# A change to a kernel

A Trainium2 kernel in Tile. Each change is traced through the code before it is run; then its result is given, and at the end why.

## The inputs

From the reference program:

~~~python
D_MODEL = 2048
BATCH = 1
SEQ = 256
DEPTH = 1
POOL_WIDTH = D_MODEL // 2
POOL_WINDOWS = (2, 4, 8, 16)
POOL_GROUPS = len(POOL_WINDOWS)
POOL_GROUP_DIM = POOL_WIDTH // POOL_GROUPS
SB_HEAD_DIM = 128
SB_HEADS = (D_MODEL // 2) // SB_HEAD_DIM
SB_WIDTH = SB_HEADS * SB_HEAD_DIM
N_BRANCHES = 2
IN_WIDTH = POOL_WIDTH + 3 * SB_WIDTH + N_BRANCHES * D_MODEL
D_FF = 4 * D_MODEL
Q_BLOCK = 128
N_MOD = 6
EPS = 1e-6
ATTN_WIDTH = D_MODEL // 2
ATTN_HEAD_DIM = 128
ATTN_HEADS = ATTN_WIDTH // ATTN_HEAD_DIM
DILATED_BRANCHES = ((128, 1), (512, 4), (2048, 16))
ROPE_THETA = 500000.0
ROPE_DIM = ATTN_HEAD_DIM // 4
HG_WIDTH = D_MODEL - ATTN_WIDTH
HG_EXPAND = 128
HG_HEADS = HG_WIDTH // HG_EXPAND
HG_CHUNK = 64
MIX_WIDTH = ATTN_WIDTH + HG_WIDTH
IN_COLS = 3 * ATTN_WIDTH + 4 * HG_WIDTH
D_FF_2 = 4 * D_MODEL
_drawn_inputs = setup_inputs
def setup_inputs(seed=0):
    out = dict(first_inputs(seed))
    for name, value in second_inputs(seed + 1).items():
        if name != "x":
            out[name + "_2"] = value
    return out
def setup_inputs(seed=0):
    import zlib
    import numpy as np
    out = dict(_drawn_inputs(seed))
    spreads = {}
    factors = {'norm1_w': 5.295,
     'q_norm_w': 8.0,
     'k_norm_w': 8.0,
     'pool_scale': 3.775,
     'norm1_w_2': 4.807,
     'q_norm_w_2': 8.0,
     'k_norm_w_2': 8.0,
     'attn_out_norm_w_2': 36.458,
     'hg_lb_logits_2': 8.0,
     'hg_norm_w_2': 8.0,
     'norm2_w_2': 11.031,
     'norm2_w': 3.852}
    for name, (base, spread) in spreads.items():
        noise = np.random.default_rng([zlib.crc32(name.encode()), seed]).standard_normal(out[name].shape)
        drawn = base * np.exp(spread * noise) if base else spread * noise
        out[name] = __import__('jax').numpy.asarray(drawn.astype(out[name].dtype))
    for name, factor in factors.items():
        out[name] = (out[name] * factor).astype(out[name].dtype)
    return out
~~~

## The kernel

This version passes the check below. Parts that the changes do not touch are left out, as marked.

~~~python
import math
from contextlib import ExitStack
import numpy as np
import concourse.bass as bass
import concourse.tile as tile
from concourse import mybir
F32 = mybir.dt.float32
F32R = mybir.dt.float32r
BF16 = mybir.dt.bfloat16
I32 = mybir.dt.int32
U8 = mybir.dt.uint8
AF = mybir.ActivationFunctionType
ALU = mybir.AluOpType
AX = mybir.AxisListType
PSUM = bass.MemoryType.PSUM
P = 128
D = 2048
S = 256
KD = D // P
NH = 8
EPS = 1e-6
NEG = -1.0e30
WINDOWS = (2, 4, 8, 16)
TWO_PI = (6.28125, float(np.float32(127 * 2.0 ** -16)),
          float(np.float32(2 * math.pi - 6.28125 - 127 * 2.0 ** -16)))
RAWB = 4
HLB = 4
LOOK = 3
ADAB = 2
_PK = {}
# ... lines 31 to 37 left out
NPK = _n
class Seg:
    def __init__(self, lhs, ks, end=None, tag="acc", end_tt=None, tail=2):
        self.lhs, self.ks, self.end, self.tag, self.end_tt = lhs, list(ks), end, tag, end_tt
        self.tail = tail if end_tt else 0
        self.acc = None
        self.left = [len(self.ks)] * 2
def lag(n):
    for _ in range(n):
        yield
class Net:
    def __init__(self, ctx, tc, A):
        self.ctx, self.tc, self.nc, self.A = ctx, tc, tc.nc, A
        mk = lambda name, bufs, **kw: ctx.enter_context(tc.tile_pool(name=name, bufs=bufs, **kw))
        self.fix = mk("fix", 1)
        self.rawp = mk("rawp", RAWB)
# ... lines 54 to 56 left out
        self.t2p = mk("t2p", 4)
# ... lines 58 to 60 left out
        self.fix.tile([P, 96], F32, tag="pad0", name="pad")
# ... lines 62 to 73 left out
        self.raw = {}
# ... lines 75 to 77 left out
    def phase(self, **pools):
        self.scope.close()
        for name, bufs in pools.items():
            setattr(self, name, self.scope.enter_context(self.tc.tile_pool(name=name, bufs=bufs)))
    def pk(self, name, j=0, n=None):
        c, w = _PK[name]
        return self.pkt[:, c + j:c + j + (w if n is None else n)]
    def t2(self, shape=(P, 512), dt=F32, name="t2"):
        return self.t2p.tile(list(shape), dt, tag="t2", name=name)
    def ms(self, shape=(P, 512), dt=F32):
        return self.psp.tile(list(shape), dt, tag="ms", name="ms")
    def tables(self, which):
        if self.set_now != which:
            self.set_now = which
            self.nc.scalar.preload_act_table_set(
                {"exp": "natural_log_exp_and_others", "sig": "sigmoid_and_others", "silu": "silu_and_others"}[which])
    def at(self, sub, f):
        self.pre_pe.setdefault(sub, []).append(f)
    def spawn(self, gen):
        self.side.append(gen)
    def add_block(self, src, units):
        b = self.nblk
        self.nblk += 1
        self.queue.append(("w", b, src))
        self.subs.append((b, 0, units[:2]))
        self.subs.append((b, 1, units[2:]))
        return 2 * b
    def add_seg(self, srcs, seg):
        first = len(self.subs)
        for i, src in enumerate(srcs):
            self.add_block(src, [(seg, k) for k in seg.ks[4 * i:4 * i + 4]])
        return first
    def add_pair(self, srcs, a, b):
        first = len(self.subs)
        for i, src in enumerate(srcs):
            self.add_block(src, [(g, g.ks[2 * i + j]) for g in (a, b) for j in range(2)])
        return first
    def add_ada(self, item):
        self.queue.append(("a", item[1:], item[0]))
    def add_call(self, f):
        self.queue.append(("f", f, None))
    def pump(self):
        while self.q_dma < len(self.queue):
            kind, what, src = self.queue[self.q_dma]
            if kind == "w":
                if what - self.prepped // 2 >= RAWB:
                    return
                t = self.rawp.tile([P, 4, 512], F32, tag="raw", name="raw")
                self.nc.sync.dma_start(out=t, in_=src)
                self.raw[what] = t
            elif kind == "a":
                if len(self.ada_dma) - self.ada_done >= ADAB:
                    return
                t = self.adap.tile([P, D], F32, tag="ada", name="ada")
                self.nc.sync.dma_start(out=t, in_=src)
                self.ada_dma.append(t)
            self.q_dma += 1
    def ada_product(self, j, mod, cb):
        t = self.ada_dma[self.ada_done]
        self.nc.vector.tensor_tensor_reduce(
            out=t, in0=t, in1=cb(), scale=1.0, scalar=0.0, op0=ALU.mult, op1=ALU.add,
            accum_out=mod[:, j:j + 1])
        self.ada_dma[self.ada_done] = None
        self.ada_done += 1
    def prep_hi(self):
        b, half, _ = self.subs[self.split]
        if half == 0:
            while True:
                kind, what, _ = self.queue[self.q_use]
                self.q_use += 1
# ... lines 148 to 150 left out
                if kind == "a":
                    self.ada_product(*what)
                    self.pump()
                else:
                    what()
        raw = self.raw[b]
        hi = self.hlp.tile([P, 2, 512], F32R, tag="hi", name="hi")
        src = raw[:, 2 * half:2 * half + 2, :]
        self.nc.scalar.copy(hi, src)
        self.hl[self.split] = hi, src
        self.split += 1
    def prep_lo(self):
        hi, src = self.hl[self.prepped]
        lo = self.hlp.tile([P, 2, 512], F32R, tag="lo", name="lo")
        self.nc.vector.tensor_tensor(out=lo, in0=src, in1=hi.bitcast(F32), op=ALU.subtract)
        self.hl[self.prepped] = (hi, lo)
        b, half, _ = self.subs[self.prepped]
        self.prepped += 1
        if half:
            del self.raw[b]
        self.pump()
    def prep_to(self, n):
        while self.prepped < min(n, len(self.subs)):
            if self.split == self.prepped:
                self.prep_hi()
            self.prep_lo()
    def interleave(self, plan):
        where = {}
        for first, step, items in plan:
            for i, it in enumerate(items):
                where.setdefault(first + int(i * step), []).append(it)
        q = self.queue
        self.queue = []
        for e in q:
            if e[0] == "w":
                for it in where.pop(e[1], ()):
                    (self.add_call if callable(it) else self.add_ada)(it)
            self.queue.append(e)
        assert not where
    def step(self):
        for g in list(self.side):
            try:
                next(g)
            except StopIteration:
                self.side.remove(g)
    def run(self):
        self.pump()
        s, n = 0, len(self.subs)
        while s < n:
            seg, norm, m = self.subs[s][2][0][0], self.fresh.get(s), 1
            t, nxt = seg.tail, None
            if norm:
                m = 4
            elif t and seg.left[0] == 2 * t and all(u[0] is seg for i in range(t) for u in self.subs[s + i][2]):
# ... lines 205 to 208 left out
            if m == 1:
                self.step()
            if norm:
                self.prep_to(s + 3)
                norm.stats(1)
            self.prep_to(s + 1 + LOOK)
            todo = []
# ... lines 216 to 218 left out
            if m == 1:
                self.unit(*todo[0][0])
                self.step()
                self.unit(*todo[0][1])
            else:
                for tt in range(2):
                    for i in range(m):
                        self.step()
                        if norm:
                            norm.between(tt, i)
                        if nxt and (tt, i) == (1, 3):
                            nxt.head(0)
                            self.prep_hi()
                            self.pre_end.append(self.prep_hi)
                        for u in todo[i]:
                            self.unit(*u, (tt,))
                        if tt and (norm or nxt and i < 2):
                            self.prep_to(s + m + 1 + i)
            s += m
        while self.side:
            self.step()
    def unit(self, seg, k, hi, lo, tts=(0, 1)):
        if seg.acc is None:
            seg.acc = [self.psp.tile([P, 512], F32, tag=seg.tag, name="acc") for _ in range(2)]
        for tt in tts:
# ... lines 244 to 247 left out
            a = seg.acc[tt]
            self.nc.tensor.matmul(a, xh, hi, start=first, stop=False)
            self.nc.tensor.matmul(a, xh, lo, start=False, stop=False)
            self.nc.tensor.matmul(a, xl, hi, start=False, stop=last)
            if last and seg.end_tt:
                while self.pre_end:
# ... lines 254 to 257 left out
    def act_tiles(self):
        tiles = {}
        def get(i):
            if i not in tiles:
                tiles[i] = self.actp.tile([P, 4, 2, S], F32R, tag="act", name="act")
            return tiles[i]
        return get, self.lhs_of(get)
    def lhs_of(self, get):
        return lambda k, part, tt: get(k // 4)[:, k % 4, part, tt * P:(tt + 1) * P]
    def rstd(self, ss, n, d, out=None):
        nc = self.nc
        w = self.fix.tile([P, 4, n], F32, tag=f"rstd{n}", name="rstd", bufs=2)
        v, r, q, u = (w[:, i, :] for i in range(4))
        self.tables("exp")
        nc.scalar.activation(u, ss, AF.Ln, scale=1.0 / d, bias=self.eps)
        nc.vector.tensor_scalar(out=v, in0=ss, scalar1=1.0 / d, scalar2=EPS, op0=ALU.mult, op1=ALU.add)
        nc.scalar.activation(r, u, AF.Exp, scale=-0.5)
        nc.vector.scalar_tensor_tensor(out=q, in0=r, scalar=-0.5, in1=r, op0=ALU.mult, op1=ALU.mult)
        nc.vector.tensor_tensor(out=q, in0=q, in1=v, op=ALU.mult)
        out = r if out is None else out
        nc.vector.scalar_tensor_tensor(out=out, in0=q, scalar=1.5, in1=r, op0=ALU.add, op1=ALU.mult)
        return out
    def split_to(self, src, dst):
        nc = self.nc
        ps = self.ms([P, 4, P])
        for i in range(4):
            nc.tensor.transpose(ps[:, i, :], src[:, i * P:(i + 1) * P], self.ident)
        nc.scalar.copy(dst[:, :, 0, :], ps)
        nc.vector.tensor_tensor(out=dst[:, :, 1, :], in0=ps, in1=dst[:, :, 0, :].bitcast(F32), op=ALU.subtract)
    def gate_rows(self, col, dst):
        nc = self.nc
        yield from lag(3)
        ps = self.ms([16, P])
        nc.tensor.transpose(ps, col, self.ident)
        row = self.t2([16, P], name="grow")
        nc.scalar.copy(row, ps)
        gd = self.dramp.tile([16, P], F32, tag="gd", name="gd")
        nc.sync.dma_start(out=gd, in_=row)
        yield from lag(3)
        nc.sync.dma_start(out=dst, in_=gd.rearrange("a b -> (a b)").partition_broadcast(P))
    def mod_cols(self, mod, b, j0, name):
        t = self.fix.tile([P, 16], F32, tag="modc", name=name, bufs=4)
        self.nc.vector.tensor_tensor(out=t, in0=mod[:, j0:j0 + 16], in1=self.pk(b, j0, 16), op=ALU.add)
        return t
    def load_c2(self):
        assert self.ada_done == 96
        self.cb = self.fix.tile([P, D], F32, tag="cb", name="cb2")
        self.nc.sync.dma_start(out=self.cb, in_=self.A["c_2"].partition_broadcast(P))
    def silu_c2(self):
        self.tables("silu")
        self.nc.scalar.activation(self.cb, self.cb, AF.Silu)
    def modulate(self, src, dst, a, b):
        nc = self.nc
        h = self.t2([P, S], name="hm")
        nc.scalar.activation(dst[:, 0, :], src, AF.Identity, bias=b, scale=a)
        nc.vector.tensor_scalar(out=h, in0=src, scalar1=a, scalar2=b, op0=ALU.mult, op1=ALU.add)
        nc.vector.tensor_tensor(out=dst[:, 1, :], in0=h, in1=dst[:, 0, :].bitcast(F32), op=ALU.subtract)
    def residual(self, g, a, tt, gate, norm=None):
        nc = self.nc
        x = self.x[:, tt, g * 512:(g + 1) * 512]
        t = self.t2(name="res")
        if norm and g == 3:
            self.tables("exp")
        nc.vector.tensor_tensor(out=t, in0=a, in1=gate[:, g * 512:(g + 1) * 512], op=ALU.mult)
        nc.vector.tensor_tensor(out=x, in0=x, in1=t, op=ALU.add)
        if norm:
            nc.scalar.activation(t, x, AF.Square, accum_out=norm.ss[:, tt, g:g + 1])
            if g == 3 and tt == 0:
                norm.stats(0)
    def ffn(self, w1p, w1, w2, norm, mod, b, ada_base, next_norm=None, out=None):
        nc = self.nc
        first = len(self.subs)
        norm.attach(first)
        st = {}
        def pools():
            self.phase(fp=4, ffp=1)
        self.at(first, pools)
        def ff1_end(ft, g):
            def end(acc):
                f = ft[g] = self.fp.tile([P, 4, 2, S], F32R, tag="f", name="f")
                rs = []
                for tt in range(2):
                    r = self.t2(name="relu")
                    nc.scalar.activation(r, acc[tt], AF.Relu)
                    nc.scalar.activation(r, r, AF.Square)
                    rs.append(r)
                def go():
                    yield from lag(2)
                    for tt in range(2):
                        self.split_to(rs[tt], f[:, :, :, tt * P:(tt + 1) * P])
                self.spawn(go())
            return end
        def make_gate():
            assert self.ada_done >= ada_base + 96
            st["gate"] = self.ffp.tile([P, D], F32, tag="gate", name="gate2")
            col = self.mod_cols(mod, b, 80, "gate2c")
            yield
            yield from self.gate_rows(col, st["gate"])
        def early(g, c):
            def end(acc):
                if "sum" not in st:
                    st["sum"] = self.ffp.tile([P, 2, D], F32, tag="sum", name="fsum")
                cs = slice(g * 512, (g + 1) * 512)
                for tt in range(2):
                    d = st["sum"][:, tt, cs]
                    if c == 0:
                        nc.scalar.copy(d, acc[tt])
                    else:
                        nc.vector.tensor_tensor(out=d, in0=acc[tt], in1=d, op=ALU.add)
                if c == 2:
                    def go():
                        for tt in range(2):
                            yield from lag(2)
                            d, x = st["sum"][:, tt, cs], self.x[:, tt, cs]
                            nc.vector.tensor_tensor(out=d, in0=d, in1=st["gate"][:, cs], op=ALU.mult)
                            nc.vector.tensor_tensor(out=x, in0=x, in1=d, op=ALU.add)
                    self.spawn(go())
            return end
        def late(g):
            def end_tt(a, tt):
                self.residual(g, a, tt, st["gate"], next_norm)
                if out is not None:
                    cs = slice(g * 512, (g + 1) * 512)
                    nc.sync.dma_start(out=out[tt, :, cs], in_=self.x[:, tt, cs])
            return end_tt
        for c in range(4):
            ft = {}
            segs = [Seg(norm.lhs, range(16), ff1_end(ft, g)) for g in range(4)]
            if c == 0:
                self.add_pair([w1p[i] for i in range(8)], *segs[:2])
            else:
                for g in range(2):
                    self.add_seg([w1[4 * c + g, i] for i in range(4)], segs[g])
            for g in (2, 3):
                self.add_seg([w1[4 * c + g, i] for i in range(4)], segs[g])
            if c == 2:
                self.at(len(self.subs) - 24, lambda: self.spawn(make_gate()))
            f_lhs = self.lhs_of(lambda i, ft=ft: ft[i])
            for g in range(4):
                seg = Seg(f_lhs, range(16), early(g, c)) if c < 3 else Seg(f_lhs, range(16), end_tt=late(g), tail=4 if next_norm and g == 3 else 2)
                self.add_seg([w2[c, g, i] for i in range(4)], seg)
    def setup(self):
        nc, fix, A = self.nc, self.fix, self.A
        row = self.mixp.tile([1, 2 * D], F32, tag="B", name="crow")
        nc.sync.dma_start(out=row[:, 0:D], in_=A["c"].unsqueeze(0))
        nc.vector.memset(row[:, D:D + P], 1.0)
        self.cb = fix.tile([P, D], F32, tag="cb", name="cb")
# ... lines 405 to 408 left out
        for i in range(4):
            ps = self.ms()
            nc.tensor.matmul(ps, row[:, D:D + P], row[:, i * 512:(i + 1) * 512], start=True, stop=True)
            self.cbps.append(ps)
        self.x = fix.tile([P, 2, D], F32, tag="x", name="x0")
        for tt in range(2):
            nc.sync.dma_start(out=self.x[:, tt, :], in_=A["x"][tt])
        self.pkt = fix.tile([P, NPK], F32, tag="pk", name="pkt")
        fix.tile([P, 72], F32, tag="pad1", name="pad")
        self.cst = fix.tile([P, 2, P], F32, tag="cst", name="cst")
        nc.sync.dma_start(out=self.cst, in_=A["cst"])
        nc.sync.dma_start(out=self.pkt, in_=A["pk"])
        self.mask = self.t2([P, P], name="mask")
        nc.sync.dma_start(out=self.mask, in_=A["mask"])
        self.ident, self.tri = (self.cst[:, i, :] for i in range(2))
        one = fix.tile([P, 1], F32, tag="one", name="one")
        nc.vector.memset(one, 1.0)
        self.ones = one.to_broadcast([P, P])
        self.eps = fix.tile([P, 1], F32, tag="eps", name="eps")
        nc.vector.memset(self.eps, EPS)
        self.mod1 = fix.tile([P, 96], F32, tag="mod1", name="mod1")
        self.mod2 = fix.tile([P, 96], F32, tag="mod2", name="mod2")
    def setup2(self):
        nc, fix = self.nc, self.fix
        self.mb16 = fix.tile([P, 2, P], BF16, tag="mb16", name="mb16")
        nc.vector.tensor_copy(self.mb16[:, 0, :], self.mask)
        nc.vector.tensor_copy(self.mb16[:, 1, :], self.ident)
        self.wq = fix.tile([P, 4], F32, tag="wq", name="wq")
        sc = 1.0 / math.sqrt(128.0)
        for i, (n, f) in enumerate((("q_norm_w", sc), ("k_norm_w", 1.0), ("q_norm_w_2", sc), ("k_norm_w_2", 1.0))):
            nc.vector.tensor_scalar(out=self.wq[:, i:i + 1], in0=self.pk(n), scalar1=f, scalar2=None, op0=ALU.mult)
    def block1(self):
        nc, A = self.nc, self.A
        mp = self.mixp
        mod = self.mod1
        cb1 = lambda: self.cb
        ada = [(A["ada1"][j], j, mod, cb1) for j in range(96)]
        get, h_lhs = self.act_tiles()
        wb = self.fix.tile([P, 16], F32, tag="sA", name="wb", bufs=2)
        st = {}
        x = self.x
        tot = self.fix.tile([P, 2], F32, tag="sstot", name="sstot", bufs=2)
        junk = mp.tile([P, D], F32, tag="u", name="junk")
        for tt in range(2):
# ... lines 453 to 460 left out
        xT = mp.tile([P, KD, S], F32, tag="B", name="xT")
        for tt in range(2):
            for c in range(4):
                ps = self.ms([P, 4, P])
                for i in range(4):
                    nc.tensor.transpose(ps[:, i, :], x[:, tt, (4 * c + i) * P:(4 * c + i + 1) * P], self.ident)
                nc.scalar.copy(xT[:, 4 * c:4 * c + 4, tt * P:(tt + 1) * P], ps)
        self.at(6, self.setup2)
        def h_tile(k):
            sAB = self.fix.tile([P, 2], F32, tag="sAB", name="sAB", bufs=2)
            nc.vector.tensor_scalar(out=sAB[:, 0:1], in0=mod[:, 16 + k:17 + k], scalar1=self.pk("norm1_w", k, 1),
                                    scalar2=wb[:, k:k + 1], op0=ALU.mult, op1=ALU.add)
            nc.vector.tensor_tensor(out=sAB[:, 1:2], in0=mod[:, k:k + 1], in1=self.pk("b_ada", k, 1), op=ALU.add)
            self.modulate(xT[:, k, :], get(k // 4)[:, k % 4, :, :], sAB[:, 0:1], sAB[:, 1:2])
        def need(k):
            self.add_ada(ada[k])
            self.add_ada(ada[16 + k])
            self.add_call(lambda: h_tile(k))
        u = mp.tile([P, 2, 1024], F32, tag="u", name="u")
        v = mp.tile([P, 2, 1024], F32, tag="v", name="v")
        qkT, m, pT, oT = [], {}, {}, {}
        place = {}
        def part(key):
            n, g = key
            if n in "uv":
                return (u if n == "u" else v)[:, :, g * 512:(g + 1) * 512]
            if n == "ga":
                if key not in place:
                    place[key] = mp.tile([P, 2, 512], F32, tag=f"po{g - 2}", name="gap")
                return place[key]
            if "qk" not in place:
                place["qk"] = self.fix.tile([P, 4, 2, 512], F32, tag="x", name="qk")
            return place["qk"][:, 2 * "qk".index(n) + g]
        def mt():
            if "t" not in m:
                m["t"] = mp.tile([P, 2, D], F32, tag="B", name="m")
            return m["t"]
        def gate_a(g, acc):
            self.tables("sig")
            for tt in range(2):
                nc.scalar.activation(mt()[:, tt, g * 512:(g + 1) * 512], acc[tt], AF.Sigmoid)
        def part_end(key, c):
            def end(acc):
                d = part(key)
                for tt in range(2):
                    if c == 0:
                        nc.scalar.copy(d[:, tt, :], acc[tt])
                    else:
                        nc.vector.tensor_tensor(out=d[:, tt, :], in0=acc[tt], in1=d[:, tt, :], op=ALU.add)
# ... lines 510 to 513 left out
                elif key[0] in "qk":
                    if not qkT:
                        qkT.extend(mp.tile([P, NH, S], F32, tag=f"po{i}", name="qkT") for i in range(2))
# ... lines 517 to 524 left out
        held = {("ga", g): Seg(h_lhs, range(16), lambda acc, g=g: gate_a(g, acc), "ms") for g in range(2)}
# ... lines 526 to 551 left out
        def ya_end(g):
            def end(acc):
                for tt in range(2):
                    mm = m["t"][:, tt, g * 512:(g + 1) * 512]
                    nc.vector.tensor_tensor(out=mm, in0=acc[tt], in1=mm, op=ALU.mult)
            return end
# ... lines 558 to 561 left out
        def gb_end(g):
            def end(acc):
                self.tables("sig")
                sgb[g] = []
                for tt in range(2):
                    sg = self.t2(name="sg")
                    nc.scalar.activation(sg, acc[tt], AF.Sigmoid)
                    sgb[g].append(sg)
            return end
        def yb_end(g):
            def end(acc):
                for tt in range(2):
                    mm = m["t"][:, tt, g * 512:(g + 1) * 512]
                    t = sgb[g][tt]
                    nc.vector.tensor_tensor(out=t, in0=acc[tt], in1=t, op=ALU.mult)
                    nc.vector.tensor_tensor(out=mm, in0=mm, in1=t, op=ALU.add)
            return end
        def m_chunk(c):
            d = mget(c)
            for tt in range(2):
                self.split_to(m["t"][:, tt, c * 512:(c + 1) * 512], d[:, :, :, tt * P:(tt + 1) * P])
# ... lines 583 to 595 left out
        def x_again():
            self.x = self.fix.tile([P, 2, D], F32, tag="x", name="x1")
            for tt in range(2):
                nc.sync.dma_start(out=self.x[:, tt, :], in_=A["x"][tt])
        def make_gate():
            assert self.ada_done >= 48
            gate["t"] = mp.tile([P, D], F32, tag="v", name="gate1")
            col = self.mod_cols(mod, "b_ada", 32, "gate1c")
            yield
            yield from self.gate_rows(col, gate["t"])
        self.at(s_wo - 8, x_again)
        self.at(s_wo + 6, lambda: self.spawn(make_gate()))
        norm = Norm(self, "norm2_w", mod, "b_ada", 48, 64)
# ... lines 609 to 614 left out
    def reg(self, w, b0, seg):
        return self.add_seg([w[b0 + i] for i in range(4)], seg)
    def qk_rms(self, q, dst, wcol, rope=None, wait=6):
        nc = self.nc
        ss = self.fix.tile([P, 2, 4], F32, tag="qss", name="qss", bufs=3)
        j = self.t2(name="qj")
        for tt in range(2):
# ... lines 622 to 626 left out
        for tt in range(2):
# ... lines 628 to 630 left out
            if rope:
# ... lines 632 to 639 left out
                tm(out=x, in0=y[:, 0], in1=y[:, 1], op=ALU.add)
        yield from lag(wait)
        for tt in range(2):
            ps = self.ms([P, 4, P])
# ... lines 644 to 647 left out
    def pool_loads(self, i):
        if i == 0:
            self.bw = self.mixp.tile([P, 4, 384], F32, tag="band", name="bw")
            self.nc.sync.dma_start(out=self.bw, in_=self.A["bands"])
            self.wp = {}
        self.wp[i] = self.mixp.tile([P, 2, 2, S], F32, tag="wp", name="wp")
        self.nc.sync.dma_start(out=self.wp[i], in_=self.A["wpool"][i])
    def pool(self, u, pT):
        its = [self.pool_group(g, u, pT) for g in range(4)]
        for pr in (its[:2], its[2:]):
            while pr:
                for it in list(pr):
                    try:
                        next(it)
                    except StopIteration:
                        pr.remove(it)
                yield
        self.pool_done = True
    def pool_group(self, g, u, pT):
# ... lines 667 to 688 left out
        if "t" not in pT:
            pT["t"] = self.fix.tile([P, NH, 2, S], F32R, tag="x", name="pT")
# ... lines 691 to 697 left out
    def sb_attention(self, qkT, v, oT):
        nc, mp = self.nc, self.mixp
        while not getattr(self, "pool_done", False):
            yield
        o32 = mp.tile([P, NH, S], F32, tag="u", name="o32")
        yield from self.heads(range(NH), 7, lambda h: self.sb_head(h, qkT, v, o32))
        for i in range(2):
            oT[i] = mp.tile([P, 4, 2, S], F32R, tag=f"po{i}", name="oT")
            src = o32[:, 4 * i:4 * i + 4, :]
            nc.scalar.copy(oT[i][:, :, 0, :], src)
            nc.vector.tensor_tensor(out=oT[i][:, :, 1, :], in0=src, in1=oT[i][:, :, 0, :].bitcast(F32), op=ALU.subtract)
            yield
    def heads(self, hs, every, make):
        hs, its, tick = list(hs), [], 0
# ... lines 712 to 722 left out
    def sb_head(self, h, qkT, v, o32):
# ... lines 724 to 731 left out
        w = mp.tile([P, 2, 384], F32, tag="band" if h % 2 else "wp", name="sbw")
# ... lines 733 to 755 left out
    def block2_consts(self, mt):
        nc, fix, A = self.nc, self.fix2, self.A
        fix.tile([P, 88], F32, tag="pad", name="pad")
        raw = mt([P, 1536], "A1", "consts")
# ... lines 760 to 764 left out
        pos = fix.tile([P, 2], I32, tag="pos", name="pos")
# ... lines 766 to 770 left out
        self.lb = fix.tile([P, 2, NH], F32, tag="lb", name="lb")
# ... lines 772 to 786 left out
        self.lvl = fix.tile([P, 7, 64], U8, tag="lvl", name="lvl")
        self.cnt = fix.tile([P, 384], U8, tag="cnt", name="cnt")
        for dst, t in zip((self.lvl, self.cnt), masks):
            nc.vector.tensor_copy(dst, t)
        yield
        self.off = fix.tile([P, 384], BF16, tag="off", name="off")
# ... lines 793 to 797 left out
        for tt in range(2):
# ... lines 799 to 804 left out
        src = ang
# ... lines 806 to 817 left out
        self.rope = fix.tile([P, 2, 2, 2, 32], F32, tag="rope", name="rope")
# ... lines 819 to 830 left out
    def block2(self, norm, next_norm):
        nc, A = self.nc, self.A
        mod = self.mod2
        mx = {}
        mt = lambda shape, tag, name, dt=F32: self.mixp.tile(shape, dt, tag=tag, name=name)
# ... lines 836 to 838 left out
        def spill():
            self.xd = self.dramp.tile([2, P, D], F32, tag="xd", name="xd")
            for tt in range(2):
                nc.sync.dma_start(out=self.xd[tt], in_=self.x[:, tt, :])
        norm.after = spill
# ... lines 844 to 864 left out
                def go():
                    lf = mt([P, 4, S], f"P{i}", "lf")
                    key = mt([P, 4, S], f"k{i}", "key")
                    hg[i]["P"], hg[i]["k"] = lf, key
                    def use(tt, ps):
                        for j in range(4):
                            h = 4 * i + j
                            nc.vector.tensor_scalar(out=lf[:, j, tt * P:(tt + 1) * P], in0=ps[:, j, :],
                                                    scalar1=self.lb[:, 1, h:h + 1], scalar2=self.lb[:, 0, h:h + 1],
                                                    op0=ALU.mult, op1=ALU.add)
                    yield from to_F(acc, AF.Sigmoid, use)
                    yield
                    self.tables("exp")
                    nc.vector.tensor_scalar(out=key, in0=lf, scalar1=-1.0, scalar2=1.0, op0=ALU.mult, op1=ALU.add)
                    for j in range(2):
                        lj = lf[:, 2 * j:2 * j + 2, :].rearrange("p a b -> p (a b)")
                        t = self.t2(name="flow")
                        nc.vector.tensor_scalar(out=t, in0=lj, scalar1=2.0 ** 64, scalar2=1.0, op0=ALU.mult, op1=ALU.min)
                        nc.vector.tensor_scalar(out=t, in0=t, scalar1=2.0 ** -64, scalar2=None, op0=ALU.max)
                        nc.vector.tensor_scalar(out=lj, in0=lj, scalar1=2.0 ** -64, scalar2=None, op0=ALU.max)
                        nc.scalar.activation(t, t, AF.Ln)
                        nc.scalar.activation(lj, lj, AF.Ln)
                        nc.vector.tensor_tensor(out=lj, in0=lj, in1=t, op=ALU.add)
# ... lines 888 to 892 left out
            def end(acc):
                def go():
                    q = mt([P, 4, S], f"q{i}", "qf")
                    hg[i]["q"] = q
                    def use(tt, ps):
                        nc.scalar.activation(q[:, :, tt * P:(tt + 1) * P], ps, AF.Copy, scale=128.0 ** -0.5)
                    yield from to_F(acc, AF.Silu, use)
                it = go()
                next(it)
                self.spawn(it)
                if i == 0:
                    self.spawn(self.hg_build(hg, mt))
# ... lines 905 to 908 left out
        def av_end(g):
            def end(acc):
                if g == 0:
                    mx["v"] = mt([P, 2, 1024], "av", "av")
                for tt in range(2):
                    nc.scalar.copy(mx["v"][:, tt, g * 512:(g + 1) * 512], acc[tt])
            return end
        def qk_end(i, g):
            def end(acc):
                if "t" not in mx:
                    mx["t"] = self.fix.tile([P, 2, NH, S], F32, tag="x", name="qkT2")
                q = []
                for tt in range(2):
                    t = self.t2(name="qs")
                    nc.scalar.copy(t, acc[tt])
                    q.append(t)
                self.spawn(self.qk_rms(q, mx["t"][:, i, 4 * g:4 * g + 4, :], self.wq[:, 2 + i:3 + i],
                                       lambda tt: self.rope[:, i, tt, :, :], 6))
                if i == 1:
                    self.spawn(self.dl_attention(mx, g, mt))
# ... lines 929 to 933 left out
        def gi_end(g):
            def end(acc):
                t = mx["gi", g] = mt([P, 2, 512], ("q1", "k1")[g], "gi")
                for tt in range(2):
                    nc.scalar.copy(t[:, tt, :], acc[tt])
            return end
        def gg_end(g):
            def end(acc):
                t = mx["gg", g] = mt([P, 2, 512], ("S", "kt")[g], "gg")
                self.tables("silu")
                for tt in range(2):
                    nc.scalar.activation(t[:, tt, :], acc[tt], AF.Silu)
                self.spawn(self.hg_out(g, hg, mx))
            return end
# ... lines 948 to 954 left out
        def m_lhs(k, part, tt):
            t = mx["m0"][k // 2][:, k % 2] if k < 4 else mget(k // 4)[:, k % 4]
            return t[:, part, tt * P:(tt + 1) * P]
# ... lines 958 to 963 left out
        def x_again():
            self.x = self.fix.tile([P, 2, D], F32, tag="x", name="x2")
            for tt in range(2):
                nc.sync.dma_start(out=self.x[:, tt, :], in_=self.xd[tt])
        def make_gate():
            assert self.ada_done >= 96 + 48
            gate["t"] = mt([P, D], "av", "gate1")
            col = self.mod_cols(mod, "b_ada_2", 32, "gate1c")
            yield
            yield from self.gate_rows(col, gate["t"])
# ... lines 974 to 978 left out
    def hg_build(self, hg, mt):
        nc = self.nc
        for i in range(2):
            yield from lag(6 if i == 0 else 0)
            Pf, key, qf = hg[i]["P"], hg[i]["k"], hg[i]["q"]
            A = hg[i]["A"] = mt([P, 4, 384], f"A{i}", "A")
# ... lines 985 to 1029 left out
    def hg_out(self, g, hg, mx):
        nc = self.nc
        A, gi, gg = hg[g]["A"], mx["gi", g], mx["gg", g]
        if g == 0:
            yield
        ss = self.fix.tile([P, 2, 4], F32, tag="qss", name="oss", bufs=3)
# ... lines 1036 to 1062 left out
    def hg_mix(self, g, mx, mget):
        nc = self.nc
        d = mget(2 + g)
        wc = self.pk("hg_norm_w_2")
        for tt in range(2):
            ps = self.ms([P, 4, P])
            for i in range(4):
                nc.tensor.transpose(ps[:, i, :], mx["gg", g][:, tt, i * P:(i + 1) * P], self.ident)
            ts = slice(tt * P, (tt + 1) * P)
            nc.scalar.activation(d[:, :, 0, ts], ps, AF.Identity, scale=wc)
            nc.vector.scalar_tensor_tensor(out=d[:, :, 1, ts], in0=ps, scalar=wc, in1=d[:, :, 0, ts].bitcast(F32),
                                           op0=ALU.mult, op1=ALU.subtract)
    def attn_out(self, mx, g, dst):
        nc = self.nc
        a = mx["a", g]
        for i in range(2):
            ps = self.ms([P, 2, S])
            for j in range(2):
                for tt in range(2):
                    nc.tensor.transpose(ps[:, j, tt * P:(tt + 1) * P], a[:, tt, (2 * i + j) * P:(2 * i + j + 1) * P],
                                        self.ident)
            for j in range(2):
                k = 4 * g + 2 * i + j
                wc = self.pk("attn_out_norm_w_2", k, 1)
                dd = dst(k)
                nc.scalar.activation(dd[:, 0, :], ps[:, j, :], AF.Identity, scale=wc)
                nc.vector.scalar_tensor_tensor(out=dd[:, 1, :], in0=ps[:, j, :], scalar=wc, in1=dd[:, 0, :].bitcast(F32),
                                               op0=ALU.mult, op1=ALU.subtract)
    def dl_attention(self, mx, g, mt):
        nc = self.nc
        yield from lag(9)
        if g == 0:
            mx["ass"] = self.fix.tile([P, 2, NH], F32, tag="ass", name="ass")
        else:
            while not mx.get("half"):
                yield
        mx["a", g] = mt([P, 2, 512], ("k0", "P1")[g], "aT")
        yield from self.heads(range(4 * g, 4 * g + 4), 6, lambda h: self.dl_head(h, mx, mt))
        mx["half"] = True
        if g == 1:
            tot = self.fix.tile([P, 2], F32, tag="sstot", name="astot", bufs=2)
            nc.vector.tensor_reduce(out=tot, in_=mx["ass"], axis=AX.X, op=ALU.add)
            r = self.rstd(tot, 2, 1024)
            for c in range(2):
                for tt in range(2):
                    a = mx["a", c][:, tt, :]
                    nc.vector.tensor_scalar(out=a, in0=a, scalar1=r[:, tt:tt + 1], scalar2=None, op0=ALU.mult)
            yield from lag(3)
            mx["m0"] = [mt([P, 2, 2, S], t, "m0", F32R) for t in ("P0", "q0")]
            self.attn_out(mx, 0, lambda k: mx["m0"][k // 2][:, k % 2])
    def dl_head(self, h, mx, mt):
        nc = self.nc
        q, k = mx["t"][:, 0, h, :], mx["t"][:, 1, h, :]
        mm = lambda *a, **kw: nc.tensor.matmul(*a, skip_group_check=True, **kw)
        z = self.ms([P, 384])
        mm(z[:, 0:P], q[:, 0:P], k[:, 0:P], start=True, stop=False)
        mm(z[:, P:], q[:, P:], k, start=False, stop=True)
        w = mt([P, 2, 384], ("P0", "q0")[h % 2], "dlw")
        p, pT = w[:, 0, :], w[:, 1, :]
        st = self.fix.tile([P, 3, 2], F32, tag="dls", name="dls", bufs=2)
        yield
        parts = (slice(0, P), slice(P, 384))
        for t, c in enumerate(parts):
            nc.vector.tensor_tensor_reduce(out=p[:, c], in0=z[:, c], in1=self.off[:, c], scale=1.0, scalar=NEG,
# ... lines 1127 to 1134 left out
        nc.vector.reciprocal(st[:, 2, :], st[:, 1, :])
        yield from lag(4)
        ps = self.ms([P, 3, P])
        for i in range(3):
            nc.tensor.transpose(ps[:, i, :], p[:, i * P:(i + 1) * P], self.ident)
        nc.scalar.copy(pT, ps.rearrange("p a b -> p (a b)"))
        yield from lag(2)
        o = self.ms([P, 2, P])
        v = [mx["v"][:, t, h * P:(h + 1) * P] for t in range(2)]
        mm(o[:, 0, :], pT[:, 0:P], v[0], start=True, stop=False)
        mm(o[:, 1, :], pT[:, P:2 * P], v[0], start=False, stop=False)
        mm(o[:, 1, :], pT[:, 2 * P:], v[1], start=False, stop=True)
        yield
        a = mx["a", h // 4]
# ... lines 1149 to 1152 left out
class Norm:
    def __init__(self, net, w_name, mod, b, j_shift, j_scale, ada=0):
        self.n, self.w_name, self.mod, self.b, self.j, self.ada = net, w_name, mod, b, (j_shift, j_scale), ada
        self.ss = net.fix.tile([P, 2, 4], F32, tag="ss", name="ss", bufs=2)
        self.r = net.fix.tile([P, 2], F32, tag="nr", name="nr", bufs=2)
        self.get, self.lhs = net.act_tiles()
        self.xn = {}
        self.after = None
    def attach(self, sub):
        n = self.n
        n.at(sub - 6, self.columns)
        n.fresh[sub] = self
        for i in range(4, 8):
            if i % 2 == 0:
                n.at(sub + 2 * i - 4, lambda i=i: self.chunk(i // 2))
            n.at(sub + 2 * i - 2, lambda i=i: self.pair(i))
    def between(self, tt, i):
        if (tt, i) == (0, 3):
            self.head(1)
            self.chunk(1)
        elif tt and i in (1, 2):
            self.pair(1 + i)
    def columns(self):
        n, (js, jc) = self.n, self.j
        assert n.ada_done >= self.ada + max(js, jc) + 16
        self.B = n.mod_cols(self.mod, self.b, js, "shiftc")
        sc = n.mod_cols(self.mod, self.b, jc, "scalec")
        self.A = n.fix.tile([P, 16], F32, tag="sA", name="sA", bufs=2)
        n.nc.vector.scalar_tensor_tensor(out=self.A, in0=sc, scalar=1.0, in1=n.pk(self.w_name), op0=ALU.add,
                                         op1=ALU.mult)
    def stats(self, tt):
        n = self.n
        tot = n.fix.tile([P, 2], F32, tag="sstot", name="sstot", bufs=2)[:, 0:1]
        n.nc.vector.tensor_reduce(out=tot, in_=self.ss[:, tt, :], axis=AX.X, op=ALU.add)
        r = self.r[:, tt:tt + 1]
        n.rstd(tot, 1, D, out=r)
        xn = self.xn[0, tt] = n.t2(name="xn")
        n.nc.vector.tensor_scalar(out=xn, in0=n.x[:, tt, 0:512], scalar1=r, scalar2=None, op0=ALU.mult)
    def chunk(self, c):
        n = self.n
        for tt in range(2):
            xn = self.xn[c, tt] = n.t2(name="xn")
            n.nc.scalar.activation(xn, n.x[:, tt, c * 512:(c + 1) * 512], AF.Copy, scale=self.r[:, tt:tt + 1])
    def head(self, tt):
        n = self.n
        nc = n.nc
        ps = n.ms([P, 4, P])
        for k in range(4):
            nc.tensor.transpose(ps[:, k, :], self.xn[0, tt][:, k * P:(k + 1) * P], n.ident)
        h = n.t2([P, 4, P], name="hm4")
        d = self.get(0)[:, :, :, tt * P:(tt + 1) * P]
        for j in range(2):
            for k in (2 * j, 2 * j + 1):
                nc.scalar.activation(h[:, k, :], ps[:, k, :], AF.Identity, bias=self.B[:, k:k + 1], scale=self.A[:, k:k + 1])
            ks = slice(2 * j, 2 * j + 2)
            nc.scalar.copy(d[:, ks, 0, :], h[:, ks, :])
        for j in range(2):
            ks = slice(2 * j, 2 * j + 2)
            nc.vector.tensor_tensor(out=d[:, ks, 1, :], in0=h[:, ks, :], in1=d[:, ks, 0, :].bitcast(F32), op=ALU.subtract)
    def pair(self, i):
        n = self.n
        nc, c = n.nc, i // 2
        ps = n.ms([P, 2, S])
        for j in range(2):
            o = ((2 * i + j) % 4) * P
            for tt in range(2):
                nc.tensor.transpose(ps[:, j, tt * P:(tt + 1) * P], self.xn[c, tt][:, o:o + P], n.ident)
        for j in range(2):
            k = 2 * i + j
            n.modulate(ps[:, j, :], self.get(k // 4)[:, k % 4, :, :], self.A[:, k:k + 1], self.B[:, k:k + 1])
        if i == 7 and self.after:
            self.after()
def net(tc, A, out):
    with ExitStack() as ctx:
        n = Net(ctx, tc, A)
        with tc.manual_schedule():
            n.phase(mixp=1)
            n.setup()
            norm = n.block1()
            norm2 = Norm(n, "norm1_w_2", n.mod2, "b_ada_2", 0, 16, 96)
            n.ffn(A["ff1p_1"], A["ff1_1"], A["ff2_1"], norm, n.mod1, "b_ada", 0, next_norm=norm2)
            norm3 = Norm(n, "norm2_w_2", n.mod2, "b_ada_2", 48, 64, 96)
            n.block2(norm2, norm3)
            n.ffn(A["ff1p_2"], A["ff1_2"], A["ff2_2"], norm3, n.mod2, "b_ada_2", 96, out=out)
            ada2 = [(A["ada2"][j], j, n.mod2, lambda: n.cb) for j in range(96)]
            r = n.ada_rest
            n.interleave([(37, 2, r[:4]), (45, 1.05, r[4:34]), (77, 3, r[34:36]), (83, 1, r[36:48]),
                          (100, 1.6, r[48:]), (127, 1, [n.load_c2]), (129, 1, [n.silu_c2]),
                          (130, 1.6, ada2[:58]), (230, 2.6, ada2[58:80]), (302, 2.5, ada2[80:])])
            n.run()
            n.scope.close()
STARTUP = 48
CHUNKS = (0, 4, 10, 16)
def startup_blocks():
    keys = [("ga", 0), ("ga", 1), ("ga", 2), ("ga", 3), ("q", 0), ("k", 0), ("q", 1), ("k", 1),
            ("u", 0), ("u", 1), ("v", 0), ("v", 1)]
    out = []
    ch = CHUNKS
    for c in range(len(ch) - 1):
        ks = range(ch[c], ch[c + 1])
        if c < len(ch) - 2:
            out += [(g, k) for k in ks for g in keys[:4]]
            rest = keys[4:]
        else:
            rest = [keys[i] for i in (2, 3, 4, 0, 5, 1, 6, 8, 7, 9, 10, 11)]
        out += [(g, k) for g in rest for k in ks]
    return [out[i:i + 4] for i in range(0, len(out), 4)]
def pack(inp):
# ... lines 1261 to 1264 left out
    for name in _PK:
        a = f(name)
        if name == "hg_lb_logits_2":
            pk.append(np.concatenate([col(a[0]), col(a[1])], 1))
        else:
            pk.append(col(a[0]))
    dev["pk"] = np.concatenate(pk, 1)
# ... lines 1272 to 1286 left out
    def groups(w):
        k, n = w.shape
        return w.reshape(k // 512, 4, P, n // 512, 512).transpose(3, 0, 2, 1, 4)
    def pair(w, a, b):
        k = w.shape[0]
        two = np.stack([w[:, a * 512:(a + 1) * 512], w[:, b * 512:(b + 1) * 512]], 1)
        return two.reshape(k // 256, 2, P, 2, 512).transpose(0, 2, 3, 1, 4).reshape(k // 256, P, 4, 512)
# ... lines 1294 to 1300 left out
    base = {"u": 0, "q": 1024, "k": 2048, "v": 3072, "ga": 4096, "gb": 6144}
    cols = lambda key: slice(base[key[0]] + 512 * key[1], base[key[0]] + 512 * key[1] + 512)
    first = np.stack([np.stack([w[k * P:(k + 1) * P, cols(key)] for key, k in bl], 1) for bl in startup_blocks()])
    dev["win1"] = np.concatenate([first, groups(w[:, 6144:]).reshape(16, P, 4, 512)])
# ... lines 1305 to 1316 left out
    dev["inv"] = np.tile(inv, (P, 1))
# ... lines 1318 to 1326 left out
_ORDER = ["x", "c", "c_2", "pk", "cst", "mask", "bands", "positions", "inv", "rope_w", "cnt", "lvl",
          "ada1", "win1", "wpool", "wa", "wb", "wop", "wo", "ff1p_1", "ff1_1", "ff2_1",
          "ada2", "win2", "woutp", "wout", "ff1p_2", "ff1_2", "ff2_2"]
def kernel(**inputs):
    import concourse.bacc as bacc
    from concourse.bass_utils import run_bass_kernel_spmd
    dev = pack(inputs)
    nc = bacc.Bacc("TRN2", target_bir_lowering=False, num_devices=1)
    arrays, aps = {}, {}
    for name in _ORDER:
        a = dev[name]
        arrays[f"in_{name}"] = a
        aps[name] = nc.dram_tensor(f"in_{name}", a.shape, mybir.dt.from_np(a.dtype), kind="ExternalInput").ap()
    out = nc.dram_tensor("out", (2, P, D), F32, kind="ExternalOutput").ap()
# ... lines 1341 to 1345 left out
~~~

## The check

Each version is built for the chip and then run in the instruction-level simulator with its race detector on. The run must end, and the outputs must be finite and agree with the reference within bounds. A version can fail by a data race, a semaphore race, a deadlock, NaN or inf, wrong values, a read of memory that it has not written, or a refusal by the build. The simulator fills memory that was never written with NaN and refuses most reads of bytes that still belong to an earlier tile. Tile gives a tile its slot at its first write; tiles of one tag take their slots in the order in which the code first writes them, while other ready work may be reordered; a deadlock over slots is found when the kernel is built. The race detector takes semaphore waits and drains, with what follows from them, as order. Queue order serves between TensorE's matmuls and transposes, except in the row-tile case below; on another engine it does not order a compute instruction's write after an earlier compute instruction's read, whatever the distance. It also counts as data races, when nothing orders them, two engines on one PSUM bank and 32-partition quadrant, reads included; two matmuls from different row tiles of one tiling mode into one bank and quadrant; and two Pool instructions in which different Q7 cores both read or both write the same 16 partitions, the cores being counted from each operand's start partition. A wait on an engine's compute instruction covers its earlier compute instructions. Most reads of SBUF or PSUM bytes last written under another tensor's name are refused, padding included.

## Change 1, to the kernel above

~~~diff
--- before.py
+++ after.py
@@ -284,6 +284,17 @@
             nc.tensor.transpose(ps[:, i, :], src[:, i * P:(i + 1) * P], self.ident)
         nc.scalar.copy(dst[:, :, 0, :], ps)
         nc.vector.tensor_tensor(out=dst[:, :, 1, :], in0=ps, in1=dst[:, :, 0, :].bitcast(F32), op=ALU.subtract)
+    def split_blocks(self, src, dst):
+        nc = self.nc
+        t = self.ms([P, 4, P])
+        s4 = src.rearrange("p (g q f) -> p g q f", g=4, q=4)
+        for a in range(4):
+            ts = slice(32 * a, 32 * a + 32)
+            for q in range(4):
+                nc.vector.transpose(t[32 * q:32 * q + 32, :, ts], s4[ts, :, q, :])
+            yield
+        nc.scalar.copy(dst[:, :, 0, :], t)
+        nc.vector.tensor_tensor(out=dst[:, :, 1, :], in0=t, in1=dst[:, :, 0, :].bitcast(F32), op=ALU.subtract)
     def gate_rows(self, col, dst):
         nc = self.nc
         yield from lag(3)
@@ -324,7 +335,7 @@
             nc.scalar.activation(t, x, AF.Square, accum_out=norm.ss[:, tt, g:g + 1])
             if g == 3 and tt == 0:
                 norm.stats(0)
-    def ffn(self, w1p, w1, w2, norm, mod, b, ada_base, next_norm=None, out=None):
+    def ffn(self, w1p, w1, w2, norm, mod, b, ada_base, next_norm=None, out=None, blocks=False):
         nc = self.nc
         first = len(self.subs)
         norm.attach(first)
@@ -344,7 +355,11 @@
                 def go():
                     yield from lag(2)
                     for tt in range(2):
-                        self.split_to(rs[tt], f[:, :, :, tt * P:(tt + 1) * P])
+                        d = f[:, :, :, tt * P:(tt + 1) * P]
+                        if blocks:
+                            yield from self.split_blocks(rs[tt], d)
+                        else:
+                            self.split_to(rs[tt], d)
                 self.spawn(go())
             return end
         def make_gate():
@@ -1233,7 +1248,7 @@
             n.ffn(A["ff1p_1"], A["ff1_1"], A["ff2_1"], norm, n.mod1, "b_ada", 0, next_norm=norm2)
             norm3 = Norm(n, "norm2_w_2", n.mod2, "b_ada_2", 48, 64, 96)
             n.block2(norm2, norm3)
-            n.ffn(A["ff1p_2"], A["ff1_2"], A["ff2_2"], norm3, n.mod2, "b_ada_2", 96, out=out)
+            n.ffn(A["ff1p_2"], A["ff1_2"], A["ff2_2"], norm3, n.mod2, "b_ada_2", 96, out=out, blocks=True)
             ada2 = [(A["ada2"][j], j, n.mod2, lambda: n.cb) for j in range(96)]
             r = n.ada_rest
             n.interleave([(37, 2, r[:4]), (45, 1.05, r[4:34]), (77, 3, r[34:36]), (83, 1, r[36:48]),
~~~

### Trace

1. The diff, hunk by hunk.
- New generator `split_blocks`: one "ms" PSUM tile `t` of [128, 4, 128] F32 (512 × 4 = 2048 bytes, one bank). It issues 16 VectorE transposes with a `yield` after each four, then one ScalarE copy and one VectorE subtract into `dst`.
- `ffn` gains `blocks=False`.
- `go()` in `ff1_end` takes `split_blocks` when `blocks` is set, else the old `split_to`.
- Only the second `ffn` passes `blocks=True`. It touches tags "ms", "t2" (`rs`) and "f".

2. Index mapping. The old code gives `ps[c, i, tok] = src[tok, 128*i + c]`. The new view is `src.rearrange("p (g q f) -> p g q f", g=4, q=4)`, so f=32 and the column is 128g+32q+f. At a=0, q=0, input partitions 0:32, [32, 4, 32], go to `t[0:32, :, 0:32]`. Each 32×32 block g transposes to `t[f, g, p] = src[p, 128g+f]`. At a=2, q=1, input partitions 64:96 at columns 128g+32+f go to output partitions 32:64, columns 64:96 of each g, so `t[32+f, g, 64+p] = src[64+p, 128g+32+f]`. At a=3, q=3, source partitions 96:128 go to `t[96:128, :, 96:128]`. With c=32q+f the result equals the old one, including the off-diagonal blocks, where input quadrant a and output quadrant q are swapped explicitly.

3. Does the copy read any word of `t` that was never written? Four values of a give columns 0:128, four of q give partitions 0:128, and `:` gives all g. That is 16 × 32 × 128 = 65,536 elements, exactly 128 × 512. All 16 transposes precede the copy in the code, so full coverage holds.

4. Operand rules. The input `r` is F32 in SBUF and the output is F32 in PSUM. The Trainium skill's PSUM page lets VectorE write PSUM with 4-byte dtypes; an F32 output meets that. There is one tensor input, so the rule on two SBUF inputs in different quadrants does not arise. Partition starts are 0/32/64/96, taken from dim 0 with a step of one row. Both free patterns are [128, 4], [1, 32]: 128 elements in runs of 32, each run exactly one transpose block. The skill's VectorE page says this transpose works in 32×32 blocks, which is how it is used. That page's path table names SBUF as the destination and the skill does not state a ban on PSUM; the builder's handling of a three-dimensional operand is also not stated. This remains a residual risk.

5. Bank conflicts. `t` fills its own bank. VectorE writes it, ScalarE reads it in `nc.scalar.copy(dst[:, :, 0, :], t)`, then VectorE reads it again. The copy has a true dependence on the 16 writes, and the subtract reads `dst[:, :, 0, :]`, which the copy writes, so the two reads are ordered. A later TensorE user of the slot starts after the tile's readers release it. The stale written-bits do not matter to the readers, and a transpose overwrites.

6. How long is each "ms" tile open? Resumes of `go`: 1 and 2 are lag; 3, 4, 5, 6 issue a=0..3 of tt=0; 7 issues the copy and subtract of tt=0 and a=0 of tt=1; 8, 9, 10 finish tt=1's blocks; 11 issues its copy. One tile is open for four resumes per tt.
Can two such generators fill the ring? `add_pair` puts both segments in each block: subs 14 and 15 end a and b, two steps apart. So two tiles are open together, first written in the order A0, B0, A1, B1. The bank count sits in omitted `__init__` lines, but `cbps` holds four "ms" tiles at once in `setup`, and the held `ga` segments also use four, so at least four slots exist. B0's copy is issued at A's step 9, before a fifth tile is needed. No cycle arises here.

7. Other "ms" users in this phase. `Norm.pair` runs at sub+6, +8, +10 and +12, ahead of the first `go` after sub 14. `gate_rows` runs near sub 8 of c=2 beside segment 0's generator: it opens one tile, and its `nc.scalar.copy(row, ps)` is issued at once. That makes two open at most.

8. Tag "t2", four slots. `rs` now lives for 11 resumes instead of 3. For the pair, A and B hold all four. The next writer of t2 is segment g=2's Relu, at the end of its eight subs, 16 steps after B ends. B's last read of `rs[1]` is at its tenth resume, so every reader is issued earlier. At c=2, `grow` takes a third slot while segment 0 holds two, and segment 1 ends 16 steps after segment 0. The final `residual` tiles at c=3 start at least 13 steps after FF1's last end, past resume 11. The slot suspicion has no instance.

9. Is `ft[3]` written before its matmuls are issued? This is the tightest place, since a read emitted before the write would take unwritten bytes. FF1 g=3 ends in the last unit of its sub, after both steps of that sub, as printed for m=1; the line calling `end` is omitted, and this takes it as called at the last unit. In the following w2 segment, k=12 is the first unit of sub 6. Steps before it: 2 × 6 + 1 = 13. The generator completes at resume 11. With c=3 the tail of 2 groups subs 6 and 7; `self.step()` at (0, 0) still precedes the unit, so 12 + 1 = 13 again. The last write leads by two steps. `ft[2]` was spawned 16 steps earlier and is first read at k=8, so it has more room; `ft[0]` and `ft[1]` are older still.

10. Tag "f", four slots. The first write of f now falls at resume 7, in both generators of a pair in code order. For c+1, f[0] is written after all w2 segments of c have been issued, so its slot's readers precede it. The closure over `f` and `rs` is per `end` call, and `d` is bound inside each generator before use, so no late binding occurs.

11. VectorE neighbours. Between the four-block groups sit `prep_lo` subtracts, some of `ada_product`'s `tensor_tensor_reduce` calls and, at c=2, `early`'s gate products. They touch other tiles. The `early` work reads "sum" and `self.x`, never `rs` or `t`. A transpose waits on ScalarE's Square only, which waits on finished accumulators; nothing there waits on a later transpose.

12. Weighing. The mapping is exact, coverage is complete, and slots and emission order hold with margin. The riskiest new access is the matmul read of `ft[3]` at k=12, closed by the two `self.step()` calls per sub: 13 steps against 11. Next is the builder's acceptance of a three-dimensional transpose into PSUM, where no printed rule objects. The forecast is a pass, with refusal by the build as the leading alternative.

Verdict before the run: it passes the check (chance of passing: 80 in 100).

### Result

The version passed the check. It also gave the right result on a Trainium2 chip.

## Why change 1 passed

A near version deadlocked:

~~~text
DeadlockException: Deadlock detected!
Tile rT_14025 (needed by I-14026, InstStreamTranspose from kernel.py::294) is waiting for a slot of tag 't2' of pool 't2p' (bufs=4); all of that tag's slots are held by relu_13996, relu_13999, relu_14019, relu_14022.
Tile raw_14034 (needed by I-14035, InstDMACopy from kernel.py::126) is waiting for a slot of tag 'raw' (without tag= or offset=, a tile's tag is its name) of pool 'rawp' (bufs=4); all of that tag's slots are held by raw_13846, raw_13895, raw_13944, raw_13979.
If the tiles on a line above must be live at the same time, raise bufs= for their tag or give some of them another tag.
  line 1356, in kernel: with tile.TileContext(nc) as tc:
~~~

From that version to this one:

~~~diff
--- before.py
+++ after.py
@@ -287,5 +287,5 @@
     def split_blocks(self, src, dst):
         nc = self.nc
-        t = self.t2([P, 4, P], name="rT")
+        t = self.ms([P, 4, P])
         s4 = src.rearrange("p (g q f) -> p g q f", g=4, q=4)
         for a in range(4):
~~~

The easiest place to break is the four-slot "t2" ring (`self.t2p = mk("t2p", 4)`). In the first FF1 chunk `add_pair` puts both segments in every block, so they end one sub apart. Segment a's generator spends the two steps of the next sub in `lag(2)`; segment b then writes its two `relu` tiles; at a's third resume the first block transpose is issued. All four slots then hold `relu` tiles that coming transposes must still read.

The near version took its result tile there: `t = self.t2([P, 4, P], name="rT")`. Its first transpose needed a fifth slot, and the slots could be freed only by transposes behind it. The message names exactly this: `rT_14025`, needed by I-14026, waits while relu_13996, relu_13999, relu_14019 and relu_14022 hold the tag. That these are the pair's four tiles is likely. The `raw_14034` line is likely a consequence, since the "raw" readers are stuck in the same queues.

This version writes `t = self.ms([P, 4, P])`. The output goes to another ring, in PSUM, so the four `relu` tiles are read and released. The 16 blocks cover the tile, and the generator ends at resume 11, before the matmul on k=12 after 13 steps. The slot rule comes from the message and the task's statement of Tile.

The trace in hindsight. Step 8 decided it: "A and B hold all four", with the next "t2" writer 16 steps on; step 6 cleared "ms". Step 12 ranked the `ft[3]` read as riskiest, though the near version broke at "t2".
Step 11 is false twice. It puts "at c=2, `early`'s gate products" between block groups: the first such product comes over 16 steps after the last FF1 end, past resume 11, and the last is done before the next FF1 segment ends. And "waits on ScalarE's Square only" omits the "ms" slot that each `t` needs at its first write. Step 8's "`rs` now lives for 11 resumes" is one too many: the last transpose that reads `rs[1]` is issued at resume 10, as the same step says later, and resume 11 reads `t`, not `rs[1]`. None of these changes the outcome.
The run settles step 4's doubt: the build takes the three-dimensional F32 transpose into PSUM, and the chip gave the right result. Step 6's slot count and step 9's call to `end` rested on left-out lines.

To carry over. When a one-shot read is stretched over several generator steps, count how many source tiles are live when the paired segment has also ended, and check that the new result tile does not need a slot in that same ring.
